# A change to a kernel

A Trainium2 kernel in raw Bass. Each change is traced through the code before it is run; then its result is given, and at the end why.

## The inputs

From the reference program:

~~~python
D_MODEL = 1024
BATCH = 1
SEQ = 128
DEPTH = 1
DEC_BATCH = 1
DEC_SEQ = 256
PAST_LEN = 128
GRID_W = 64
POOL_WIDTH = 512
POOL_GROUPS = 4
POOL_GROUP_DIM = POOL_WIDTH // POOL_GROUPS
POOL_WINDOWS = (2, 4, 8, 16)
MLSTM_HEADS = 4
MLSTM_HEAD_DIM = 128
MLSTM_WIDTH = MLSTM_HEADS * MLSTM_HEAD_DIM
MIX_WIDTH = POOL_WIDTH + MLSTM_WIDTH
N_DIR = 2
GATE_COLS = N_DIR * 2 * MLSTM_HEADS
IN_COLS = POOL_WIDTH + 4 * MLSTM_WIDTH + GATE_COLS
CHUNK = 64
N_EXPERTS = 64
TOP_K = 6
N_EXPERT_GROUPS = 8
TOPK_GROUPS = 4
EXPERT_DIM = 256
SHARED_DIM = 256
ROUTED_SCALE = 2.5
N_MOD = 6
EPS = 1e-6
kernel_name = "hybrid_pool_mlstm_moe_flow_step"
_drawn_inputs = setup_inputs
def setup_inputs(seed: int = 0) -> dict:
    key = jax.random.key(seed)
    ks = jax.random.split(key, 26)
    D = D_MODEL
    H, Dh = MLSTM_HEADS, MLSTM_HEAD_DIM
    def nrm(k, shape, s):
        return jax.random.normal(k, shape, jnp.float32) * s
    def gain(k):
        return 1.0 + nrm(k, (DEPTH, D), 0.05)
    b_i = nrm(ks[0], (DEPTH, N_DIR, 1, H), 0.1)
    b_f = 3.0 + 3.0 * jax.random.uniform(ks[1], (DEPTH, N_DIR, 1, H), jnp.float32)
    return {
        "x_prompt": nrm(ks[2], (BATCH, SEQ, D), 1.0),
        "x_sample": nrm(ks[3], (DEC_BATCH, DEC_SEQ, D), 1.0),
        "state_C": nrm(ks[4], (DEC_BATCH, DEPTH, N_DIR, H, Dh, Dh), 0.3),
        "state_n": nrm(ks[5], (DEC_BATCH, DEPTH, N_DIR, H, Dh), 0.3),
        "state_m": nrm(ks[6], (DEC_BATCH, DEPTH, N_DIR, H), 1.0),
        "c": nrm(ks[7], (DEC_BATCH, D), 1.0),
        "c_ctx": nrm(ks[8], (D,), 1.0),
        "w_ada": nrm(ks[9], (DEPTH, D, N_MOD * D), 0.5 * D ** -0.5),
        "b_ada": nrm(ks[10], (DEPTH, N_MOD * D), 0.1),
        "g_pre_mix": gain(ks[11]),
        "w_in": nrm(ks[12], (DEPTH, D, IN_COLS), D ** -0.5),
        "b_gate": jnp.concatenate([b_i, b_f], axis=2),
        "w_pool": nrm(ks[13], (DEPTH, POOL_GROUPS, POOL_GROUP_DIM, POOL_GROUP_DIM), POOL_GROUP_DIM ** -0.5),
        "pool_scale": 1.0 + nrm(ks[14], (DEPTH, POOL_WIDTH), 0.1),
        "w_out": nrm(ks[15], (DEPTH, MIX_WIDTH, D), MIX_WIDTH ** -0.5),
        "g_post_mix": gain(ks[16]),
        "g_pre_ffn": gain(ks[17]),
        "w_router": nrm(ks[18], (DEPTH, D, N_EXPERTS), D ** -0.5),
        "b_router": nrm(ks[19], (DEPTH, N_EXPERTS), 0.01),
        "w_expert_gu": nrm(ks[20], (DEPTH, N_EXPERTS, D, 2 * EXPERT_DIM), D ** -0.5),
        "w_expert_down": nrm(ks[21], (DEPTH, N_EXPERTS, EXPERT_DIM, D), EXPERT_DIM ** -0.5),
        "w_shared_gu": nrm(ks[22], (DEPTH, D, 2 * SHARED_DIM), D ** -0.5),
        "w_shared_down": nrm(ks[23], (DEPTH, SHARED_DIM, D), SHARED_DIM ** -0.5),
        "g_post_ffn": gain(ks[24]),
    }
def setup_inputs(seed=0):
    import zlib
    import numpy as np
    out = dict(_drawn_inputs(seed))
    spreads = {}
    factors = {'g_post_ffn': 4.048}
    for name, (base, spread) in spreads.items():
        noise = np.random.default_rng([zlib.crc32(name.encode()), seed]).standard_normal(out[name].shape)
        drawn = base * np.exp(spread * noise) if base else spread * noise
        out[name] = __import__('jax').numpy.asarray(drawn.astype(out[name].dtype))
    for name, factor in factors.items():
        out[name] = (out[name] * factor).astype(out[name].dtype)
    return out
~~~

## The kernel

This version passes the check below. Parts that the changes do not touch are left out, as marked.

~~~python
from contextlib import ExitStack
import numpy as np
import concourse.bass as bass
from concourse import mybir
P = 128
D = 1024
NC = D // P
T_CTX, T_LAT = 128, 256
T = T_CTX + T_LAT
NT = T // P
GRID_W = 64
WINDOWS = (2, 4, 8, 16)
# ... lines 13 to 28 left out
SLOTS = 5
PSLOTS = 4
RING = 8
BATCH = 4
FIXED = 6
# ... lines 34 to 42 left out
def blocks_of(rank):
    if rank < FIXED:
        return 2
    return 3 if rank < FIXED + TRIPLES else 1 if rank >= FIRST_SINGLE else 2
def plan():
    three = list(range(FIXED, FIXED + TRIPLES))
    two = list(range(FIXED + TRIPLES, FIRST_SINGLE))
# ... lines 50 to 54 left out
    groups = [[(r, 2) for r in range(f, f + 2)] for f in range(0, FIXED, 2)]
# ... lines 56 to 62 left out
    assert not three and not two and not one and len(groups) == FIXED // 2 + total
    out = []
    for g in groups:
        first, made = 0, []
        for r, n in g:
            assert n == blocks_of(r)
            made.append((r, first, n))
            first += n
        assert first == 4
        out.append(made)
    return out
PLAN = plan()
GROUPS = len(PLAN)
LOADS = [r for g in PLAN for r, _, _ in g]
BATCHES = [[0, 1, 2]] + [list(range(k, min(k + BATCH, GROUPS))) for k in range(3, GROUPS, BATCH)]
NB = len(BATCHES)
BATCH_OF = [(b, j) for b, groups in enumerate(BATCHES) for j in range(len(groups))]
ENDS = [groups[-1] + 1 for groups in BATCHES]
assert FIXED == 2 * len(BATCHES[0]) and SLOTS <= FIXED and sorted(LOADS) == list(range(NE)) and LOADS[:FIXED] == list(range(FIXED))
# ... lines 82 to 97 left out
def shape_constants():
# ... lines 99 to 109 left out
    c[:, C_KEY:C_END] = -np.arange(NE) + LIFT * (np.arange(NE) < FIXED)
# ... lines 111 to 117 left out
def pool_constants():
    c = np.zeros((P, len(WINDOWS), T_CTX + 2 * T_LAT), np.float32)
    for g, w in enumerate(WINDOWS):
# ... lines 121 to 125 left out
    def __init__(self, engine, semaphore, count=0):
        self.engine, self.semaphore, self.count = engine, semaphore, count
# ... lines 128 to 135 left out
def build_layer(nc, t_in, t_out):
    with ExitStack() as ctx:
# ... lines 138 to 150 left out
        def sem(name):
            return ctx.enter_context(nc.semaphore(name))
        w_gu, w_dn, w_lo, tail = [], [], [], []
        for s in range(PSLOTS):
            w_lo.append(at(f"w_lo{s}", [P, NC, 2 * F], cursor[0], F32R))
            w_gu.append(place(f"w_gu{s}", [P, NC, 2 * F]))
# ... lines 157 to 159 left out
        assert NB % 2 == 1
# ... lines 161 to 188 left out
        items = at("items", [P, 8], cursor[0] + 1920)
# ... lines 190 to 197 left out
        w_gu.append(at("w_gu4", [P, NC, 2 * F], Z + 24576))
        w_dn.append(at("w_dn4", [P, 2, D], Z + 40960))
        assert cursor[0] <= nc.sbuf_usable_end, (cursor[0], nc.sbuf_usable_end)
# ... lines 201 to 272 left out
        own_key = at("own_key", [NE, NE], BC + 22784)
        beaten = at("beaten", [NE, NE], BC + 23040)
        ranked = at("ranked", [NE, NE], BC + 23296)
        diag_s = at("diag_s", [NE, NE], BC + 23552)
        sum_sq = small[:, 0:3]
        rstd = small[:, 3:6]
        den = small[:, 6:9]
        rden = small[:, 9:12]
        wsum = small[:, 12:15]
        m0 = small[0:36, 15:16]
        b_gate = small[0:36, 16:18]
        pool_scale = small[:, 18:22]
        ct = small[:, 22:38].rearrange("p (m c) -> p m c", m=2)
        eps = small[:, 38:39]
        sum_sq2 = small[:, 40:43]
        rstd2 = small[:, 43:46]
        psum = ctx.enter_context(nc.psum_tensor("psum", [P, 8 * 512], F32))
        def bank(b, a=0, z=512):
            return psum[:, 512 * b + a:512 * b + z]
# ... lines 292 to 297 stand in the diff
        dn_used = [sem(f"dn_used{s}") for s in range(SLOTS)]
        out_sem, m_out = sem("out_sem"), sem("m_out")
        dve_own, act_own = sem("dve_own"), sem("act_own")
        q_in, sel_ready, ada_part, ada_summed = sem("q_in"), sem("sel_ready"), sem("ada_part"), sem("ada_summed")
        zeroed, sc_ready, sq_ready, xn_ready = sem("zeroed"), sem("sc_ready"), sem("sq_ready"), sem("xn_ready")
        mod_ready, modT_done, modT_ready = sem("mod_ready"), sem("modT_done"), sem("modT_ready")
        mod_a_ready, h1_act, h1_dve = sem("mod_a_ready"), sem("h1_act"), sem("h1_dve")
        wgp_ready, gates_done, z_done, z_act, z_dve = (
            sem("wgp_ready"), sem("gates_done"), sem("z_done"), sem("z_act"), sem("z_dve"))
        abs_ready, soft_ready, scans_ready, w_ready, nat_ready = (
            sem("abs_ready"), sem("soft_ready"), sem("scans_ready"), sem("w_ready"), sem("nat_ready"))
        gT_done, gT_ready, em_ready, ktok_done, ktok_ready = (
            sem("gT_done"), sem("gT_ready"), sem("em_ready"), sem("ktok_done"), sem("ktok_ready"))
        w_hi_ready, w_lo_ready, half_used = sem("w_hi_ready"), sem("w_lo_ready"), sem("half_used")
        th_ready, tl_ready, mhi_ready = sem("th_ready"), sem("tl_ready"), sem("mhi_ready")
        dT_done, dT_ready, yp_done, yp_ready = sem("dT_done"), sem("dT_ready"), sem("yp_done"), sem("yp_ready")
        st_done, nm_done, masked, e_ready, p_ready = (
            sem("st_done"), sem("nm_done"), sem("masked"), sem("e_ready"), sem("p_ready"))
        pv_read, state_done = sem("pv_read"), sem("state_done")
        pv_done, nd_ready, unit_ready, kw_ready, c_ready = (
            sem("pv_done"), sem("nd_ready"), sem("unit_ready"), sem("kw_ready"), sem("c_ready"))
        yml_ready, mT_done, mT_ready, mods_out, mods_final = (
            sem("yml_ready"), sem("mT_done"), sem("mT_ready"), sem("mods_out"), sem("mods_final"))
        bc_in = [sem("bc_ctx_in"), sem("bc_lat_in")]
        wo_done, msq, tn_ready, x1_ready, xsq, hp_ready, hi_ready, lo_ready = (
            sem("wo_done"), sem("msq"), sem("tn_ready"), sem("x1_ready"), sem("xsq"), sem("hp_ready"),
            sem("hi_ready"), sem("lo_ready"))
        h2T_done, h2T_ready = sem("h2T_done"), sem("h2T_ready")
        logit_done, prob_ready, emask_ready, pos_done, item_ready, tab_done, tab_ready = (
            sem("logit_done"), sem("prob_ready"), sem("emask_ready"), sem("pos_done"), sem("item_ready"),
            sem("tab_done"), sem("tab_ready"))
        beaten_ready, rank_done, order_item_ready, order_done, order_ready = (
            sem("beaten_ready"), sem("rank_done"), sem("order_item_ready"), sem("order_done"), sem("order_ready"))
        sh_gu_done = sem("sh_gu_done")
        silu_ready, a_ready, aT_done, actT_ready = (
            sem("silu_ready"), sem("a_ready"), sem("aT_done"), sem("actT_ready"))
        f_done, f_added = sem("f_done"), sem("f_added")
        oh_ready, slots_done, wsl_ready = sem("oh_ready"), sem("slots_done"), sem("wsl_ready")
        hgT_done, hgT_ready, ident_ready = sem("hgT_done"), sem("hgT_ready"), sem("ident_ready")
        iota_ready, x_saved, x_back = sem("iota_ready"), sem("x_saved"), sem("x_back")
        ohT_ready, yhi_ready, y_ready = sem("ohT_ready"), sem("yhi_ready"), sem("y_ready")
        grow2_ready, gate_out, gate_rows_in, total_done, fsq, y_out = (
            sem("grow2_ready"), sem("gate_out"), sem("gate_rows_in"), sem("total_done"),
            sem("fsq"), sem("y_out"))
# ... lines 342 to 344 left out
            engine.dma_start(mod_dram[m, first:end, :].rearrange("i (j x) -> j i x", j=4), modrow[m:m + 97:32, first:end, :])\
                .then_inc(semaphore, 16)
        def row_from_dram(engine, dst, m, first, semaphore):
            engine.dma_start(dst, mod_dram[m:m + 1, first:first + 2, :].rearrange("m i x -> m (i x)").broadcast_to([P, D]))\
                .then_inc(semaphore, 16)
        w_ada = t_in["w_ada"][0].rearrange("(p c) n -> p c n", c=NC)
        w_in = t_in["w_in"][0].rearrange("(c p) n -> p c n", p=P)
        w_out = t_in["w_out"][0].rearrange("(c p) n -> p c n", p=P)
        w_sgu = t_in["w_shared_gu"][0].rearrange("(p c) n -> p c n", c=NC)
        w_sdn = t_in["w_shared_down"][0].rearrange("(p j) n -> p j n", j=2)
        w_egu = t_in["w_expert_gu"][0].rearrange("e (p c) n -> e p c n", c=NC)
        w_edn = t_in["w_expert_down"][0].rearrange("e (p j) n -> e p j n", j=2)
        COL = {"u": 0, "q": MW, "k": 2 * MW, "v": 3 * MW, "o": 4 * MW}
        order = ["a0", "a1", "a2", "a3", "q", "a4", "a5", "k", "v", "a6", "a7", "o", "u", "a8", "a9",
                 "w0", "w1", "a10", "a11", "s"]
        chunk = {name: i for i, name in enumerate(order)}
        PRE = len(order) // PSLOTS
        assert len(order) % PSLOTS == 0 and chunk["s"] % PSLOTS == PSLOTS - 1
        def pre(s):
# ... lines 364 to 371 stand in the diff
                return w_ada[:, :, 512 * i:512 * (i + 1)]
            if name[0] == "w":
                i = int(name[1:])
                return w_out[:, :, 512 * i:512 * (i + 1)]
            if name == "s":
                return w_sgu
            return w_in[:, :, COL[name]:COL[name] + MW]
        def dn_base(s):
            return 1 if s == PSLOTS - 1 else 0
        z_units = ([("q", i) for i in range(H)] + [("k", i) for i in range(H)] + [("v", i) for i in range(NT)]
                   + [("o", i) for i in range(NT)] + [("u", i) for i in range(NT)])
        by_act = [n for n, (w, _) in enumerate(z_units) if w in "qko"]
        by_dve = [n for n, (w, _) in enumerate(z_units) if w in "vu"]
        ends = {n: w for n, (w, _) in enumerate(z_units) if n + 1 == len(z_units) or z_units[n + 1][0] != w}
        def wait_chunk(engine, name):
            engine.wait_ge(gu_used[chunk[name] % PSLOTS], chunk[name] // PSLOTS + 1)
        def wait_unit(engine, n):
            if n in ends:
                wait_chunk(engine, ends[n])
# ... lines 391 to 398 left out
        SPLIT = [(w, half) for w in ("q", "k", "v", "o", "u", "w0", "w1") for half in range(2)]
        PARTS = ((0, 2), (2, 4), (4, 8))
        def half_free(engine, k):
            if k >= 2:
                w, half = SPLIT[k - 2]
                if half == 0:
# ... lines 405 to 407 left out
        def low(engine, k):
            w, half = SPLIT[k]
            s = chunk[w] % PSLOTS
            cs = slice(4 * half, 4 * half + 4)
            engine.wait_ge(w_hi_ready, k + 1)
            engine.tensor_tensor(w_lo[s][:, cs, :], w_gu[s][:, cs, :], w_hi[half][:, :, :].bitcast(F32), ALU.subtract)\
# ... lines 414 to 420 left out
        def natural(d, tile):
            if d == 0:
                return slice(P * tile, P * tile + P)
            first = T_CTX - 1 if tile == 0 else T - 1 - P * (tile - 1)
            last = first - P
            return slice(first, last if last >= 0 else None, -1)
        def blocks(d):
            return [(0, 0), (1, 1), (1, 2) if d == 0 else (2, 1), (2, 2)]
        def products(t, n):
            h, d = divmod(n, 2)
            row = H * d + h
            if n >= 1:
                t.wait_ge(c_ready, n)
            for i in range(1, NT):
                ins = t.matmul(bank(7, DV * (i - 1), DV * i), qT[:, h, P * i:P * i + P], c0n[:, row, :],
                               start=True, stop=True)
            t.wait_ge(kw_ready, n + 1)
            t.matmul(bank(7, 2 * DV, 3 * DV), kw[n % 2][:, :], v1[:, 0, h, :], start=True, stop=True).then_inc(state_done, 1)
            t.wait_ge(p_ready, n + 1)
            if n >= 1:
                t.wait_ge(pv_read, 2 * n)
            pt = p_t[n % 2]
            bl = blocks(d)
            for qs in range(NT):
                mine = [b for b in range(4) if bl[b][1] == qs]
                for b in mine:
                    ins = t.matmul(bank(6, DV * qs, DV * (qs + 1)), pt[:, b, :], v1[:, bl[b][0], h, :],
# ... lines 448 to 455 stand in the diff
        assert all(len(groups) == BATCH for groups in BATCHES[1:])
        def chunks_of(k):
            b, j = BATCH_OF[k]
            if b == NB - 1 or (b == 0 and j == 0):
                return []
            return [(b + 1, c) for c in (range(4 * j - 4, 4 * j) if b == 0 else (2 * j, 2 * j + 1))]
        unit = [{(c, j): NC * j + c for c in range(NC) for j in range(3)},
                {(c, j): BATCH * c + j for c in range(NC) for j in range(BATCH)}]
        for b in range(1, NB - 1):
            unit.append({(2 * j + u, g): unit[b][4 * u + g, j] for j in range(BATCH) for u in range(2)
                         for g in range(len(BATCHES[b + 1]))})
        bits = hgT[:, :, :].rearrange("p (a b c d e) q -> p a b c d e q", a=2, b=2, c=2, d=2, e=2)
        def columns_of(b, c):
            first = unit[b][c, 0]
            steps = [unit[b][c, g] - first for g in (1, 2)]
            assert all(unit[b][c, g] == first + sum(d for n, d in enumerate(steps) if g >> n & 1)
                       for g in range(len(BATCHES[b])))
            if len(BATCHES[b]) == 3:
                return hgT[:, :, :].rearrange("p (g c) q -> p c g q", c=NC)[:, c, 0:3, :], False
            at_bit = [slice(None) if 1 << (4 - n) in steps else first >> (4 - n) & 1 for n in range(5)]
# ... lines 476 to 481 left out
        def _(sp):
            for i in range(NT):
                src = t_in["x_prompt"][0] if i == 0 else t_in["x_sample"][0, P * (i - 1):P * i, :]
                sp.dma_start(x[:, i, :], src).then_inc(x_in, 16)
            a7, o = chunk["a7"], chunk["o"]
            for name in order[:a7] + ["o", "a7"] + order[o + 1:]:
                i = chunk[name]
                s = i % PSLOTS
                if i >= PSLOTS:
                    sp.wait_ge(gu_used[s], i // PSLOTS)
                if name == "q":
                    sp.dma_start(w_gu[s][:, 0:NC // 2, :], chunk_source(name)[:, 0:NC // 2, :]).then_inc(q_in, 16)
                    sp.dma_start(w_gu[s][:, NC // 2:NC, :], chunk_source(name)[:, NC // 2:NC, :]).then_inc(gu_in[s], 16)
                    continue
                sp.dma_start(w_gu[s][:, :, :], chunk_source(name)).then_inc(gu_in[s], 16)
                if name == "s":
                    wait_chunk(sp, "w1")
                    sp.dma_start(w_dn[s][:, :, :], w_sdn).then_inc(dn_in[s], 16)
            for e in (0, 1, 2, 4, 3):
                if e < PSLOTS:
                    sp.wait_ge(gu_used[e], PRE)
                else:
                    sp.wait_ge(out_sem, 32)
                    sp.wait_ge(xsq, NT)
# ... lines 506 to 512 stand in the diff
            for k in range(GROUPS):
# ... lines 514 to 524 stand in the diff
                    sp.dma_start(w_dn[late][:, :, :], w_edn[late]).then_inc(dn_in[late], 16)
                for n, e in chosen_e.items():
                    s = n % SLOTS
                    sp.wait_ge(dn_used[s], n // SLOTS + dn_base(s))
                    sp.dma_start(w_dn[s][:, :, :], (w_edn[e:e + 1] if LOADS[n] < FIXED else w_edn[bass.ds(e, 1)]).rearrange("e p j n -> p (e j) n"))\
                        .then_inc(dn_in[s], 16)
            sp.wait_ge(hgT_done, NC * NB)
            sp.wait_ge(slots_done, GROUPS)
            sp.wait_ge(tab_ready, 1)
            sp.dma_start(x[:, :, :], x_dram).then_inc(x_back, 16)
            n_pairs = sp.value_load(table_e[0:1, N_TAB:N_TAB + 1], min_val=0, max_val=OVER_PAIRS)
            def over_pair(jj, q):
# ... lines 537 to 546 stand in the diff
                over_pair(0, 0)
            with sp.Else():
                sp.nop()
            with sp.If(n_pairs > 1):
                over_pair(0, 1)
                with sp.Fori(1, OVER_PAIRS // 2) as jj:
                    for q in range(2):
                        with sp.If(jj * 2 + q < n_pairs):
                            over_pair(jj, q)
                        with sp.Else():
                            sp.nop()
            with sp.Else():
                sp.nop()
            for i in range(NT):
                sp.wait_ge(y_out, i + 1)
                dst = t_out[0][0] if i == 0 else t_out[1][0, P * (i - 1):P * i, :]
                sp.dma_start(dst, x[:, i, :]).then_inc(out_sem, 16)
            sp.wait_ge(out_sem, 16 * (NT + 2))
            sp.wait_ge(m_out, 32)
        @block.scalar
        def _(a):
            own = Chain(a, act_own)
            a.wait_ge(zeroed, 1)
            for m, name in enumerate(("c_ctx", "c")):
                src = (t_in["c_ctx"] if m == 0 else t_in["c"][0]).rearrange("(p c) -> p c", c=NC)
                a.dma_start(ct[:, m, :], src).then_inc(ct_in, 16)
# ... lines 573 to 580 left out
            def high(k):
                w, half = SPLIT[k]
# ... lines 583 to 585 left out
                else:
                    a.wait_ge(gu_in[i % PSLOTS], 16 * (i // PSLOTS + 1))
                half_free(a, k)
                a.activation(w_hi[half][:, :, :], w_gu[i % PSLOTS][:, 4 * half:4 * half + 4, :], ACT.Copy)\
                    .then_inc(w_hi_ready, 1)
            high(0)
            def shifted(c):
                for m, (lo, hi) in enumerate(((0, T_CTX), (T_CTX, T))):
# ... lines 594 to 690 left out
            def exponentials(n):
# ... lines 692 to 700 left out
                for b, (ks, qs) in enumerate(blocks(d)):
                    src = em[d][:, qs, :] if ks == qs else bank(4 + d, P * qs, P * qs + P)
                    ins = a.activation(e_t[n % 2][:, b, :], src, ACT.Exp, bias=gT[:, 0, ks, row:row + 1])
# ... lines 704 to 731 left out
            def h2T_evac(i):
                for half in range(2):
                    a.wait_ge(h2T_done, 2 * i + half + 1)
                    a.activation(hT[:, 4 * half:4 * half + 4, P * i:P * i + P],
                                 bank(2 * i + half).rearrange("p (c t) -> p c t", c=4), ACT.Copy).then_inc(h2T_ready, 1)
# ... lines 737 to 763 left out
            h2T_evac(2)
            a.wait_ge(logit_done, 1)
            a.activation(s_prob[:, :, :], bank(6, 0, NT * NE).rearrange("p (i e) -> p i e", i=NT), ACT.Sigmoid)\
                .then_inc(prob_ready, 1)
            def actT_evac(count, dst):
                a.wait_ge(aT_done, count)
                a.activation(dst[:, :, :], bank(7, 0, F).rearrange("p (j s) -> p j s", j=2), ACT.Copy)\
                    .then_inc(actT_ready, 1)
            for i in range(NT):
                if i:
                    sh_silu(i)
                actT_evac(i + 1, actT_s)
            def hgT_evac(b, c):
                width = P * len(BATCHES[b])
                dst, high_first = columns_of(b, c)
                src = bank(c % 2, 0, width)
                if width == BATCH * P:
                    src = src.rearrange("p (h l q) -> p h l q" if high_first else "p (h l q) -> p l h q", h=2, l=2)
                else:
                    src = src.rearrange("p (g q) -> p g q", q=P)
# ... lines 784 to 794 stand in the diff
            a.wait_ge(gate_out, 32)
            for k in range(GROUPS):
                s_last, loads = load_wait(first_load[k + 1] - 1)
                chunks = chunks_of(k)
                gate(k, s_last, loads)
                for b, c in chunks[:4]:
                    hgT_evac(b, c)
                actT_evac(k + (NT + 1), actT)
                y_high(s_last, loads)
                for b, c in chunks[4:]:
# ... lines 805 to 811 stand in the diff
                        .then_inc(hgT_ready, 1)
                gate(p, 2 * q + 1, loads)
                actT_evac(p + (NT + 1), actT)
                y_high(2 * q + 1, loads)
            a.wait_ge(tab_ready, 1)
            n_pairs = a.value_load(table_e[0:1, N_TAB:N_TAB + 1], min_val=0, max_val=OVER_PAIRS)
            with a.If(n_pairs > 0):
                over(0, 0)
            with a.Else():
                a.nop()
            with a.If(n_pairs > 1):
                over(0, 1)
                with a.Fori(1, OVER_PAIRS // 2) as jj:
                    for q in range(2):
                        with a.If(jj * 2 + q < n_pairs):
                            over(jj, q)
                        with a.Else():
                            a.nop()
            with a.Else():
# ... lines 831 to 839 left out
        def _(v):
# ... lines 841 to 879 left out
            def shifted(c):
                for m, (lo, hi) in enumerate(((0, T_CTX), (T_CTX, T))):
# ... lines 882 to 896 left out
            def ada_sums(i, c_first=0, c_end=NC):
# ... lines 898 to 900 left out
                if c_first == 0:
                    v.wait_ge(gu_in[s], 16 * (n // PSLOTS + 1))
# ... lines 903 to 914 left out
                for c in range(c_first, c_end):
                    for m in range(2):
                        part = bank((4 if i == 4 else 6) + m)
                        out, w, k = part if c < NC - 1 else ada_acc[i][:, m, :], w_gu[s][:, c, :], scT[:, c, m:m + 1]
# ... lines 919 to 925 left out
                        ins.then_inc(*((gu_used[s], 1) if (c, m) == (NC - 1, 1) else (ada_part, 1)))
            v.wait_ge(gate_in, 16 * 5)
            for d in range(2):
                for g in range(2):
                    here = slice(64 * g + 32 * d, 64 * g + 32 * d + H)
                    there = slice(8 * d + 4 * g, 8 * d + 4 * g + H)
# ... lines 932 to 937 left out
            for b, dst in enumerate((g_in, g_lf)):
# ... lines 939 to 963 left out
            for n, rows in enumerate((g_u, g_b, g_t)):
# ... lines 965 to 1143 left out
            def f_first(i):
                for n in range(2):
                    if (i, n) != (NT - 1, 1):
                        v.wait_ge(f_done, 2 * i + n + 1)
                    else:
                        v.wait_ge(dn_used[PSLOTS - 1], 1)
# ... lines 1150 to 1169 left out
            own.link(v.tensor_reduce(items[0:NE, 0:1], own_key[:, :], AX.X, ALU.add))
            v.tensor_scalar(beaten[:, :], key[0:NE, :], items[0:NE, 0:1], None, ALU.is_lt).then_inc(beaten_ready, 1)
            def slots_of(e, weights, rows, column, first, width, after=None):
                own.add(v.tensor_copy(weights[:, :, 2 + 2 * column:4 + 2 * column],
                                      comb2[:, :, bass.ds(e, 1), :].rearrange("p i o w -> p i (o w)")))
                for i in range(NT):
                    dst = rows[:, i, first:first + width]
                    if after is None:
                        ins = v.tensor_scalar(dst, iota[:, 0:width], posm[:, i, bass.ds(e, 1)], None, ALU.is_equal)
                    else:
                        ins = v.tensor_scalar(dst, iota[:, 0:width], after, posm[:, i, bass.ds(e, 1)], ALU.add, ALU.is_equal)
# ... lines 1181 to 1183 left out
            def make_onehot(b, j):
# ... lines 1185 to 1188 left out
                for column, (r, first, n) in enumerate(PLAN[k]):
                    e = r if r < FIXED else v.value_load(table_e[0:1, r:r + 1], min_val=0, max_val=NE - 1)
# ... lines 1191 to 1196 left out
            def make_onehot_over(jj, q):
                for half in range(2):
                    item = jj * 4 + (2 * q + half)
                    e = v.value_load(table_e[0:1, bass.ds(item + NE, 1)], min_val=0, max_val=NE - 1)
                    ins = slots_of(e, token_w[:, 0, 0, :, :], onehot_over, half, CAP * half, CAP, rank0[:, bass.ds(item, 1)])
                    if half == 0:
                        own.add(ins)
                ins.then_inc(oh_ready, 1)
            def tokens_of(made, j, ring, parts):
# ... lines 1206 to 1208 left out
                for column, (first, end) in enumerate(parts):
                    q = slice(first, end)
# ... lines 1211 to 1231 left out
            own.link(v.tensor_reduce(items[0:NE, 1:2], ranked[:, :], AX.X, ALU.add))
            v.tensor_scalar(diag_s[:, :], ident[0:NE, 0:NE], items[0:NE, 1:2], None, ALU.mult).then_inc(order_item_ready, 1)
# ... lines 1234 to 1237 left out
            own.link(v.tensor_scalar(part[:, :], ranks_of, float(FIXED + TRIPLES), float(BLOCK), ALU.is_lt, ALU.mult))
            own.link(v.tensor_tensor(alloc[:, :], alloc[:, :], part[:, :], ALU.add))
            own.link(v.tensor_scalar(part[:, :], ranks_of, float(FIXED), -float(BLOCK), ALU.is_lt, ALU.mult))
# ... lines 1241 to 1247 left out
            def over_items():
# ... lines 1249 to 1258 left out
                own.link(v.tensor_reduce(items[:, 0:1], match2[:, :, :].rearrange("p r e -> p (r e)"), AX.X, ALU.add))
# ... lines 1260 to 1262 left out
                own.link(v.tensor_reduce(items[:, 1:2], match2[:, :, :].rearrange("p r e -> p (r e)"), AX.X, ALU.add))
                own.link(v.tensor_scalar(items[:, 1:2], items[:, 1:2], FAR, None, ALU.add))
                own.add(v.tensor_scalar(diag_e[:, :], ident[:, 0:N_OVER + 2], items[:, 0:1], None, ALU.mult))
                v.tensor_scalar(diag_r[:, :], ident[:, 0:N_OVER + 2], items[:, 1:2], None, ALU.mult).then_inc(item_ready, 1)
# ... lines 1267 to 1288 left out
            def over_count():
                own.link(v.tensor_scalar(match[0:1, 0, 0:OVER_PAIRS], const[0:1, C_IOTA:C_IOTA + OVER_PAIRS], 2.0,
                                         index[0:1, ROUNDS - 1, NE - 1:NE], ALU.mult, ALU.is_lt))
                own.link(v.tensor_reduce(items[0:1, 2:3], match[0:1, 0, 0:OVER_PAIRS], AX.X, ALU.add))
                by_parity = match[0:1, 0, 0:OVER_PAIRS].rearrange("p (n two) -> p two n", two=2)
                own.link(v.tensor_reduce(items[0:1, 3:5], by_parity, AX.X, ALU.add))
                own.link(v.tensor_tensor(items[0:1, 3:4], items[0:1, 3:4], items[0:1, 4:5], ALU.subtract))
                own.link(v.tensor_copy(table_e[0:1, N_TAB + 1:N_TAB + 2], items[0:1, 3:4]))
                v.tensor_copy(table_e[0:1, N_TAB:N_TAB + 1], items[0:1, 2:3]).then_inc(tab_ready, 1)
                v.wait_ge(tab_ready, 1)
            for k in range(GROUPS):
                b, j = BATCH_OF[k]
                nxt = found_after(k - 1) if k else None
                if nxt is not None:
                    for m, g in enumerate(BATCHES[nxt]):
# ... lines 1304 to 1326 left out
            def over(jj, q):
                p = jj * 2 + (GROUPS + q)
                own.count = jj * (2 * STEPS) + (count0 + q * STEPS)
                make_onehot_over(jj, q)
                tokens_of(p + 1, 0, q, HALVES)
                f_add(jj * 2 + (GROUPS + q - 1))
# ... lines 1333 to 1340 left out
            with v.If(n_pairs > 1):
                over(0, 1)
                with v.Fori(1, OVER_PAIRS // 2) as jj:
                    for q in range(2):
                        with v.If(jj * 2 + q < n_pairs):
                            over(jj, q)
# ... lines 1347 to 1366 left out
        def _(g):
            g.wait_ge(zeroed, 2)
            ada_rows = t_in["b_ada"][0].rearrange("(i j x) -> j i x", i=12, j=4)
            for m in range(2):
                g.dma_start(modrow[m:m + 97:32, :, :], ada_rows).then_inc(rows_in, 16)
                for n, name in enumerate(("g_pre_mix", "g_post_mix", "g_pre_ffn")):
                    g.dma_start(grow[m:m + 97:32, n, :, :], t_in[name][0].rearrange("(i j x) -> j i x", i=2, j=4))\
                        .then_inc(rows_in, 16)
            g.wait_ge(gu_in[3], 16)
# ... lines 1376 to 1389 left out
            for m in range(2):
                for k, first in enumerate((4, 8, 6)):
# ... lines 1392 to 1411 left out
        def _(t):
            def ada(i):
# ... lines 1414 to 1417 left out
                t.wait_ge(gu_in[s], 16 * (n // PSLOTS + 1))
# ... lines 1419 to 1422 left out
                for c in range(NC):
                    for j in range(4):
                        ins = t.matmul(bank(b, P * (i % 4), P * (i % 4) + P)[32 * j:32 * j + 32, :],
                                       scT[:, c, :], w_gu[s][:, c, P * j:P * j + P],
                                       start=(c == 0), stop=(c == NC - 1), tile_position=(0, 32 * j))
                ins.then_inc(gu_used[s], 1)
# ... lines 1429 to 1455 left out
            def z_chunk(w):
                units = [n for n, (name, _) in enumerate(z_units) if name == w]
                s = chunk[w] % PSLOTS
                for half in range(2):
                    t.wait_ge(w_lo_ready, SPLIT.index((w, half)) + 1)
                    if w == "q":
                        t.wait_ge(tl_ready, 1 if half == 0 else len(PARTS))
                    for n in units:
                        i = z_units[n][1]
                        prior = before(n)
                        if half == 0 and prior is not None:
# ... lines 1467 to 1470 left out
                        for j in range(4):
                            c = 4 * half + j
                            if n == 0 and c == PARTS[1][0]:
                                t.wait_ge(tl_ready, 2)
                            if w in "qk":
                                cols = slice(DH * i, DH * (i + 1))
                                ins = three(t, bank(z_bank(n), 0, T), (w_hi[half][:, j, cols], w_lo[s][:, c, cols]),
                                            (tT_hi[half][:, j, :], tT_lo[:, c, :]), c == 0, c == NC - 1)
                            else:
                                cols = slice(P * i, P * (i + 1))
                                ins = three(t, bank(z_bank(n)), (tT_hi[half][:, j, cols], tT_lo[:, c, cols]),
                                            (w_hi[half][:, j, :], w_lo[s][:, c, :]), c == 0, c == NC - 1)
                        if half:
                            ins.then_inc(gu_used[s] if n in ends else z_done, 1)
                    if half == 0:
# ... lines 1486 to 1523 left out
            def differences(g):
                if g >= 2:
                    t.wait_ge(dT_ready, g - 1)
                cols = slice(P * g, P * g + P)
# ... lines 1528 to 1555 left out
            def minus_maxima(n):
# ... lines 1557 to 1559 left out
                q = slice(32 * d, 32 * d + H)
# ... lines 1561 to 1575 left out
            def wo_step(n, half, i):
                s = chunk[f"w{n}"] % PSLOTS
                for j in range(4):
                    c = 4 * half + j
                    cols = slice(P * i, P * (i + 1))
                    ins = three(t, bank(2 * i + n), (tT_hi[half][:, j, cols], tT_lo[:, c, cols]),
                                (w_hi[half][:, j, :], w_lo[s][:, c, :]), c == 0, c == NC - 1)
                if half == 0 and i == NT - 1:
                    ins.then_inc(half_used, 1)
                elif half == 1 and i == NT - 1:
                    ins.then_inc(gu_used[s], 1)
                elif half == 1 and n == 1:
# ... lines 1588 to 1608 left out
            for step in range(3 * NT):
                (n, half), i = rest[step // NT], step % NT
                if step < NT:
                    t.wait_ge(mT_ready, i + 1)
                if i == 0:
                    t.wait_ge(w_lo_ready, SPLIT.index((f"w{n}", half)) + 1)
                wo_step(n, half, i)
# ... lines 1616 to 1622 left out
            def sh_gu(i, between=None):
                t.wait_ge(gu_in[s_sh], 16 * PRE)
                for c in range(NC):
                    if c % 4 == 0:
                        t.wait_ge(h2T_ready, 2 * i + c // 4 + 1)
                    if c == 4 and between is not None:
                        tokens_T(between)
                    ins = t.matmul(bank(SH_BANK[i]), hT[:, c, P * i:P * i + P], w_gu[s_sh][:, c, :],
                                   start=(c == 0), stop=(c == NC - 1))
                ins.then_inc(sh_gu_done if i < NT - 1 else gu_used[s_sh], 1)
            def transposes(count, src):
                t.wait_ge(a_ready, count)
                for j in range(2):
                    ins = t.transpose(bank(7, P * j, P * j + P), src[:, j, :], ident)
# ... lines 1637 to 1648 left out
            def sh_down(i):
                t.wait_ge(actT_ready, i + 1)
                t.wait_ge(dn_in[s_sh], 16)
                for n in range(2):
# ... lines 1653 to 1657 left out
                    ins.then_inc(f_done if (i, n) != (NT - 1, 1) else dn_used[s_sh], 1)
# ... lines 1659 to 1704 left out
                ins.then_inc(slots_done, 1)
            def batch_slots(b):
                for j, k in enumerate(BATCHES[b]):
                    slots(onehot[b % 2][:, :, P * j:P * j + P], token_w[:, b % 2, j, :, :], j, len(PLAN[k]))
            def combine(p, c, par):
                i, n = divmod(c, 2)
                t.wait_ge(f_added, p * 6 + (c + 5))
                for part in (y_hi, y_lo):
                    ins = t.matmul(bank(5 + n), onehotT[par][:, i, :], part[:, 512 * n:512 * (n + 1)],
                                   start=(part is y_hi), stop=(part is y_lo))
                ins.then_inc(f_done, 1)
            def tiles_of(group_slots, width):
                made = []
                for s, first, end in group_slots:
                    for col in range(first, end, width):
                        made.append((s, slice(col, col + width), col + width == end))
                return made
            def over_rows():
                t.wait_ge(item_ready, 1)
# ... lines 1724 to 1741 stand in the diff
                            ins = t.matmul(bank(3 + n)[rows, :], actT[:, j, rows], w_dn[s][:, j, 512 * n:512 * (n + 1)],
                                           start=(j == 0), stop=(j == 1), tile_position=(0, rows.start))
                            if n == 1 and j == 1 and last:
                                ins.then_inc(dn_used[s], 1)
            batch_slots(0)
            def combines(k):
                for c in range(6 if k else 0):
                    if c == 0:
                        t.wait_ge(y_ready, k)
                        t.wait_ge(ohT_ready, k)
                    yield combine(k - 1, c, (k + 1) % 2)
            for k in range(GROUPS):
                uses = [load_wait(first_load[k] + m) for m in range(len(PLAN[k]))]
                tiles = tiles_of([(s, BLOCK * f, BLOCK * (f + n)) for (s, _), (_, f, n) in zip(uses, PLAN[k])],
                                 2 * BLOCK if all(n == 2 for _, _, n in PLAN[k]) else BLOCK)
                b, j = BATCH_OF[k]
                t.wait_ge(hgT_ready, NC * (b + 1))
                gate_up(tiles, lambda c: hgT[:, unit[b][c, j], :], uses)
                chunks = chunks_of(k)
# ... lines 1761 to 1767 left out
                else:
                    for m, c in chunks:
                        for some in (range(0, NT), range(NT, 2 * NT)):
                            gather(m, c, some)
                            next(outputs, None)
                    if not chunks:
                        for u in range(4):
                            next(outputs, None)
                if k == 0:
                    sh_down(2)
                transposes(k + (NT + 1), act)
                for u in range(2):
                    next(outputs, None)
                down(k, tiles, uses)
                for m, c in chunks[4:]:
                    gather(m, c)
                if k == OVER_STEP + 1:
                    over_rows()
                if found_after(k) is not None:
# ... lines 1787 to 1793 stand in the diff
                slots(onehot_over, token_w[:, 0, 0, :, :], 0, 2)
                t.wait_ge(hgT_ready, p * 2 + (NC * NB - 2 * GROUPS))
                for c in range(NC):
                    for i in range(NT):
                        for part in (h_hi, h_lo):
                            ins = t.matmul(bank(c // 4, P * (c % 4), P * (c % 4) + P), part[:, i, c, :], onehot_over[:, i, :],
                                           start=(i == 0 and part is h_hi), stop=(i == NT - 1 and part is h_lo))
                    if c % 4 == 3:
                        ins.then_inc(hgT_done, 1)
                t.wait_ge(y_ready, p)
                t.wait_ge(ohT_ready, p)
                for c in range(6):
                    combine(jj * 2 + (GROUPS + q - 1), c, (GROUPS + q - 1) % 2)
                t.wait_ge(hgT_ready, p * 2 + (NC * NB - 2 * GROUPS + 2))
                gate_up(tiles, lambda c: hgT_over[:, c, :], uses)
                transposes(p + (NT + 1), act)
                down(p, tiles, uses)
            def total_so_far(c):
                i, n = divmod(c, 2)
                t.matmul(bank(c), ident, f_acc[:, i, 512 * n:512 * (n + 1)], start=True, stop=False)
# ... lines 1814 to 1837 left out
            with t.Else():
                odd = t.value_load(table_e[0:1, N_TAB + 1:N_TAB + 2], min_val=0, max_val=1)
                over(0, 0)
                with t.If(n_pairs > 1):
                    over(0, 1)
                    with t.Fori(1, OVER_PAIRS // 2) as jj:
                        for q in range(2):
                            with t.If(jj * 2 + q < n_pairs):
                                over(jj, q)
# ... lines 1847 to 1862 left out
def kernel(**inputs):
# ... lines 1864 to 1871 left out
    for key, a in arrays.items():
        t_in[key[3:]] = nc.dram_tensor(key, a.shape, mybir.dt.from_np(a.dtype), kind="ExternalInput").ap()
    t_out = [nc.dram_tensor(f"out_{i}", shape, F32, kind="ExternalOutput").ap() for i, shape in enumerate(_OUTS)]
# ... lines 1875 to 1877 left out
~~~

## The check

Each version is built for the chip and then run in the instruction-level simulator with its race detector on. The run must end, and the outputs must be finite and agree with the reference within bounds. A version can fail by a data race, a semaphore race, a deadlock, NaN or inf, wrong values, a read of memory that it has not written, or a refusal by the build. The simulator fills memory that was never written with NaN and refuses most reads of bytes that still belong to an earlier tile. The race detector takes semaphore waits and drains, with what follows from them, as order. Queue order serves between TensorE's matmuls and transposes, except in the row-tile case below; on another engine it does not order a compute instruction's write after an earlier compute instruction's read, whatever the distance. It also counts as data races, when nothing orders them, two engines on one PSUM bank and 32-partition quadrant, reads included; two matmuls from different row tiles of one tiling mode into one bank and quadrant; and two Pool instructions in which different Q7 cores both read or both write the same 16 partitions, the cores being counted from each operand's start partition. A wait on an engine's compute instruction covers its earlier compute instructions. Most reads of SBUF or PSUM bytes last written under another tensor's name are refused, padding included.

## Change 1, to the kernel above

~~~diff
--- before.py
+++ after.py
@@ -292,6 +292,7 @@
         x_in, ct_in, const_in = sem("x_in"), sem("ct_in"), sem("const_in")
         rows_in, gate_in, pool_in = sem("rows_in"), sem("gate_in"), sem("pool_in")
         state_in, router_in, grow2_in = sem("state_in"), sem("router_in"), sem("grow2_in")
+        gu_first = [sem(f"gu_first{s}") for s in range(SLOTS)]
         gu_in = [sem(f"gu_in{s}") for s in range(SLOTS)]
         dn_in = [sem(f"dn_in{s}") for s in range(SLOTS)]
         gu_used = [sem(f"gu_used{s}") for s in range(SLOTS)]
@@ -364,8 +365,7 @@
             return PRE if s < PSLOTS else 0
         def loads_of(s):
             return len(range(s, NE, SLOTS))
-        OVER_LOADS = PRE + loads_of(0)
-        assert all(pre(s) + loads_of(s) == OVER_LOADS for s in range(4))
+        assert all(pre(s) == PRE and loads_of(s) == loads_of(0) for s in range(4))
         def chunk_source(name):
             if name[0] == "a" and name != "a":
                 i = int(name[1:])
@@ -448,8 +448,11 @@
                                    start=(b == mine[0]), stop=(b == mine[-1]))
             ins.then_inc(pv_done, 1)
         def load_wait(n):
-            return n % SLOTS, pre(n % SLOTS) + 1 + n // SLOTS
+            return n % SLOTS, 1 + n // SLOTS
         first_load = [sum(len(g) for g in PLAN[:k]) for k in range(GROUPS + 1)]
+        HALF = (slice(0, NC // 2), slice(NC // 2, NC))
+        def gu_half(s, h):
+            return gu_first[s] if h is HALF[0] else gu_in[s]
         def refills(k):
             return [n + SLOTS for n in range(first_load[k], first_load[k + 1]) if n + SLOTS < NE]
         OVER_STEP = BATCHES[NB - 2][0]
@@ -506,7 +509,8 @@
                     sp.wait_ge(h2T_done, 2 * NT)
                     sp.wait_ge(hi_ready, NT)
                     sp.wait_ge(lo_ready, NT)
-                sp.dma_start(w_gu[e][:, :, :], w_egu[e]).then_inc(gu_in[e], 16)
+                for h in HALF:
+                    sp.dma_start(w_gu[e][:, h, :], w_egu[e, :, h, :]).then_inc(gu_half(e, h), 16)
                 if not dn_base(e):
                     sp.dma_start(w_dn[e][:, :, :], w_edn[e]).then_inc(dn_in[e], 16)
             sp.wait_ge(order_ready, 1)
@@ -514,11 +518,13 @@
                 chosen_e = {n: LOADS[n] if LOADS[n] < FIXED else
                             sp.value_load(table_e[0:1, LOADS[n]:LOADS[n] + 1], min_val=0, max_val=NE - 1)
                             for n in refills(k)}
-                for n, e in chosen_e.items():
-                    s = n % SLOTS
-                    sp.wait_ge(gu_used[s], pre(s) + n // SLOTS)
-                    sp.dma_start(w_gu[s][:, :, :], (w_egu[e:e + 1] if LOADS[n] < FIXED else w_egu[bass.ds(e, 1)]).rearrange("e p c n -> p (e c) n"))\
-                        .then_inc(gu_in[s], 16)
+                for half, h in enumerate(HALF):
+                    for n, e in chosen_e.items():
+                        s = n % SLOTS
+                        sp.wait_ge(gu_used[s], pre(s) + (2 * (n // SLOTS) - 1 + half))
+                        src = w_egu[e:e + 1, :, h, :] if LOADS[n] < FIXED else w_egu[bass.ds(e, 1), :, h, :]
+                        sp.dma_start(w_gu[s][:, h, :], src.rearrange("e p c n -> p (e c) n"))\
+                            .then_inc(gu_half(s, h), 16)
                 if k == 0:
                     late = PSLOTS - 1
                     sp.wait_ge(dn_used[late], dn_base(late))
@@ -537,10 +543,11 @@
                 for half in range(2):
                     s = 2 * q + half
                     e = sp.value_load(table_e[0:1, bass.ds(jj * 4 + (NE + s), 1)], min_val=0, max_val=NE - 1)
-                    sp.wait_ge(gu_used[s], jj + OVER_LOADS)
-                    sp.dma_start(w_gu[s][:, :, :], w_egu[bass.ds(e, 1)].rearrange("e p c n -> p (e c) n"))\
-                        .then_inc(gu_in[s], 16)
-                    sp.wait_ge(dn_used[s], jj + (OVER_LOADS - PRE + dn_base(s)))
+                    sp.wait_ge(gu_used[s], jj * 2 + (PRE + 2 * loads_of(s)))
+                    for h in HALF:
+                        sp.dma_start(w_gu[s][:, h, :], w_egu[bass.ds(e, 1), :, h, :].rearrange("e p c n -> p (e c) n"))\
+                            .then_inc(gu_half(s, h), 16)
+                    sp.wait_ge(dn_used[s], jj + (loads_of(s) + dn_base(s)))
                     sp.dma_start(w_dn[s][:, :, :], w_edn[bass.ds(e, 1)].rearrange("e p j n -> p (e j) n"))\
                         .then_inc(dn_in[s], 16)
             with sp.If(n_pairs > 0):
@@ -784,11 +791,11 @@
                 a.wait_ge(hgT_done, NC * b + c + 1)
                 a.activation(dst, src, ACT.Copy).then_inc(hgT_ready, 1)
             def gate(p, s_last, loads):
-                a.wait_ge(gu_used[s_last], loads)
+                a.wait_ge(gu_used[s_last], loads * 2 + pre(s_last))
                 a.wait_ge(a_ready, p + NT)
                 a.activation(sil[:, :], bank(2, 0, F), ACT.Silu).then_inc(silu_ready, 1)
             def y_high(s_last, loads):
-                a.wait_ge(dn_used[s_last], loads + (dn_base(s_last) - pre(s_last)))
+                a.wait_ge(dn_used[s_last], loads + dn_base(s_last))
                 a.activation(y_hi[:, :], bank(3, 0, 1024), ACT.Copy).then_inc(yhi_ready, 1)
             for c in range(NC):
                 hgT_evac(0, c)
@@ -805,7 +812,7 @@
                     hgT_evac(b, c)
             def over(jj, q):
                 p = jj * 2 + (GROUPS + q)
-                loads = jj + (OVER_LOADS + 1)
+                loads = jj + (loads_of(0) + 1)
                 for n in range(2):
                     a.wait_ge(hgT_done, p * 2 + (NC * NB - 2 * GROUPS + n + 1))
                     a.activation(hgT_over[:, 4 * n:4 * n + 4, :], bank(n).rearrange("p (c s) -> p c s", c=4), ACT.Copy)\
@@ -1724,18 +1731,22 @@
                 t.matmul(bank(7, 256, 256 + N_OVER + 2), ones, diag_e[:, :], start=True, stop=True)
                 t.matmul(bank(7, 384, 384 + N_OVER + 2), ones, diag_r[:, :], start=True, stop=True).then_inc(tab_done, 1)
             def gate_up(tiles, column, uses):
-                for s, loads in uses:
-                    t.wait_ge(gu_in[s], loads * 16)
                 for c in range(NC):
+                    if c % (NC // 2) == 0:
+                        for s, loads in uses:
+                            if c == 0:
+                                t.wait_ge(gu_first[s], loads * 16)
+                            else:
+                                t.wait_ge(gu_in[s], loads * 16 + 16 * pre(s))
                     for s, rows, last in tiles:
                         ins = t.matmul(bank(2)[rows, :], column(c)[:, rows], w_gu[s][:, c, :],
                                        start=(c == 0), stop=(c == NC - 1), tile_position=(0, rows.start))
-                        if c == NC - 1 and last:
+                        if c in (NC // 2 - 1, NC - 1) and last:
                             ins.then_inc(gu_used[s], 1)
             def down(p, tiles, uses):
                 t.wait_ge(actT_ready, p + (NT + 1))
                 for s, loads in uses:
-                    t.wait_ge(dn_in[s], (loads + (dn_base(s) - pre(s))) * 16)
+                    t.wait_ge(dn_in[s], (loads + dn_base(s)) * 16)
                 for n in range(2):
                     for j in range(2):
                         for s, rows, last in tiles:
@@ -1787,7 +1798,7 @@
                     batch_slots(found_after(k))
             def over(jj, q):
                 p = jj * 2 + (GROUPS + q)
-                loads = jj + (OVER_LOADS + 1)
+                loads = jj + (loads_of(0) + 1)
                 uses = [(2 * q, loads), (2 * q + 1, loads)]
                 tiles = tiles_of([(2 * q, 0, CAP), (2 * q + 1, CAP, P)], CAP)
                 t.wait_ge(oh_ready, p + (NB + 1 - GROUPS))
~~~

### Trace

1. The hunks, in order.
- Semaphores: five new ones, `gu_first[0..4]`.
- `OVER_LOADS` goes away; the assert now compares `pre(s)` and `loads_of(s)` for slots 0 to 3.
- `load_wait` returns `1 + n // SLOTS`, without `pre`. `HALF` and `gu_half` are new.
- SP first loads: two DMAs per slot, on chunks 0:4 and 4:8 of `w_gu[e]`.
- SP refills: half 0 of every refill of group k, then half 1, with new `gu_used` thresholds.
- SP `over_pair`: a new threshold, two half DMAs, and `dn_used` rewritten.
- ACT `gate` and `y_high`: rewritten thresholds. ACT `over`: `loads` changes.
- PE `gate_up`: waits at c = 0 and c = 4, increments at c = 3 and c = 7. PE `down` and `over`: rewritten counts.

2. Semaphore total. Counting the printed `sem(...)` names gives about 138, and five more make about 143. The Trainium skill's overview page gives 256 per NeuronCore. Some of the 256 on the core are reserved, and names in left-out lines cannot be counted. No tensor is added, so space does not change.

3. Constants. `order` has 20 names and PSLOTS = 4, so PRE = 5, with `pre(s)` = 5 for s = 0..3 and 0 for s = 4. `loads_of(0)` covers 0, 5, ..., 60, which is 13; `loads_of(3)` covers 3, ..., 63, also 13; slots 1 and 2 end at 61 and 62, also 13. The assert holds. Slot 4 has 12 loads and takes no part in the overflow path.

4. Helper and slices. `gu_half` tests `h is HALF[0]`. Each caller iterates over `HALF` itself, so the identity holds, giving `gu_first` for chunks 0:4 and `gu_in` for 4:8. Both names are set in `build_layer` before the engine bodies run.

5. Are the new DMA operands legal? `w_egu[e, :, h, :]` is [128, 4, 512], and so is `w_gu[e][:, h, :]`. For the dynamic form, `w_egu[bass.ds(e, 1), :, h, :]` is [1, 128, 4, 512], rearranged with `(e c)`. Could that merge fail on a sliced c? The e step is 128·8·512 elements and the c step is 512. Before the change, e also had a step other than 8·512, and the merge rests on e having size 1 in both forms. The slice brings no new condition. The inner run of 4·512 elements stays contiguous, and dim 0 is the partition on the SBUF side. This closes.

6. First loads. For e = 0, SP waits `gu_used[0] >= 5`, the last preparatory use, then issues both halves. `gu_first[0]` goes 0 to 16. `gu_in[0]` goes from 80 to 96: q is split with its first half on `q_in`, so slot 0 still received five increments of 16. For e = 4 the older waits (`out_sem`, `xsq`, `h2T_done`, `hi_ready`, `lo_ready`) stand before both halves. `gu_first[4]` = 16 and `gu_in[4]` = 16.

7. PE group 0: loads 0 and 1, `uses` = [(0, 1), (1, 1)]. At c = 0 the waits are `gu_first[0] >= 16` and `gu_first[1] >= 16`. At c = 4 they are `gu_in[0] >= 16 + 80 = 96` and the same for slot 1. Those are the sums of step 6. For slot 4, `gu_in[4] >= 16 + 0`. Chunk c = 4..7 is read only after the second wait and chunk c = 0..3 only after the first, so each half has its own completed DMA before its first read.

8. Releases. `if c in (NC // 2 - 1, NC - 1) and last` fires at c = 3 and c = 7, once per load each, since `last` holds only for the tile ending at `end`. With group 0, `gu_used[0]` goes 5, 6, 7. A three-block load has three tiles of one block; the marked one is the third, after the other two at the same c. Could the c = 3 release leave a first-half read in flight? The Trainium skill's PSUM page states that matmuls start and complete in program order, so the marked matmul covers every earlier read of chunks 0..3 of that slot.

9. Refill thresholds. Load 5 is slot 0 with n // 5 = 1. Half 0 waits 5 + (2 − 1 + 0) = 6, half 1 waits 7. Those are the values of step 8. A middle load, 32, is slot 2 with m = 6: half 0 waits 5 + 11 = 16, half 1 waits 17. After six earlier loads the count is 5 + 12 = 17, with 16 at the c = 3 release of the sixth. Slot 4, load 9: half 0 waits 1, half 1 waits 2. Last load, 63, is slot 3 with m = 12: 28 and 29, against 5 + 24 = 29. All agree. While PE still reads chunks 4..7, the half-0 DMA writes only 0..3; the bytes are disjoint.

10. Can two DMAs be in flight on one semaphore, which the Trainium skill's DMA page warns against? `gu_first[0]` for load 5 is issued after `gu_used[0] >= 6`, which PE reaches only after it waited for `gu_first[0] >= 16`. `gu_in[0]` for load 5 follows `gu_used[0] >= 7`, after the wait for 96. For s = 0..3 the first expert use of `gu_in[s]` follows `gu_used[s] >= 5`, after the preparatory chunks landed. Each count has one DMA outstanding.

11. Could the new SP order deadlock? In iteration k SP waits for the c = 3 releases of all group k's loads, then the c = 7 releases, then `dn_used`. A group has at most four loads, so load l of group k was refilled while SP handled load l − 5, in an earlier group. PE's c = 4 wait in group k therefore never depends on an SP instruction behind SP's wait for group k. For k = 0 the refills are loads 5 and 6. The `late` load waits `dn_used[3] >= 1` from `sh_down(2)`, which PE runs after `gate_up` of group 0, and `down(1)` then finds it. The cycle does not close.

12. ACT. `a.wait_ge(gu_used[s_last], loads * 2 + pre(s_last))`: for k = 0, slot 1, loads = 1 gives 7, the c = 7 release, not the c = 3 one. Slot `s_last` is last in `uses`, so its final tile is this group's last write to bank 2 and the activation cannot meet this group's `gate_up` writes there. For load 63 it is 13·2 + 5 = 31 = 5 + 26. `y_high` waits `loads + dn_base(s_last)`; the old form added `pre` in `loads` and subtracted it, so the number is unchanged. Likewise in `down`: slot 3, first load, (1 + 1)·16 = 32, the shared weights plus one expert.

13. Overflow pairs. `loads = jj + 14`. SP waits `jj * 2 + (5 + 26)`: 31 at jj = 0, the value after 13 loads; 33 at jj = 1, after one overflow load. PE waits `gu_first >= 224 = 14·16` and `gu_in >= 224 + 80 = 304 = (5 + 14)·16`. ACT waits 14·2 + 5 = 33, the second release. At jj = 1 these are 240, 320 and 35. SP's down wait is `jj + (13 + dn_base(s))`, the old 18 − 5 + base. The `tiles` call makes one tile of CAP columns per slot, with `last` true, so two releases per load occur here too. Expressions such as `loads * 2 + pre` have the form of `p * 6 + (c + 5)`, already used with register values.

14. Other users. The DVE and PE lines left out around the group loop could read `gu_used` or call `load_wait`; they are not shown and the verdict does not rest on them. Printed waits on `gu_used` outside the expert part use `wait_chunk` with values at most 5, met before any doubled increment. The wait inside the bank 2 accumulation adds no access: rows keep `start=(c == 0)`, and the tiles are column tiles at `(0, rows.start)`.

15. Weighing. No fault was found. The riskiest new access is the half-0 refill DMA into `w_gu[s][:, 0:4, :]` while PE still works on that slot; it is closed by the wait `pre(s) + (2 * (n // SLOTS) - 1 + half)` matching the c = 3 release. Thresholds agree for first, middle, last and overflow loads, and no wait cycle appears. The forecast is that the version passes, with a small remainder for lines not printed.

Verdict before the run: it passes the check (chance of passing: 91 in 100).

### Result

The version passed the check. It also gave the right result on a Trainium2 chip.

## Why change 1 passed

A near version failed with a semaphore race:

~~~text
SemaphoreRace: PE (I-8481) waits for semaphore $109 gu_in0 >= 96, which can be met by SP (I-224) (incremented it to 96) and also by SP (I-225) (incremented it to 112): on hardware the wait may pass after either.
~~~

From that version to this one:

~~~diff
--- before.py
+++ after.py
@@ -293,4 +293,5 @@
         rows_in, gate_in, pool_in = sem("rows_in"), sem("gate_in"), sem("pool_in")
         state_in, router_in, grow2_in = sem("state_in"), sem("router_in"), sem("grow2_in")
+        gu_first = [sem(f"gu_first{s}") for s in range(SLOTS)]
         gu_in = [sem(f"gu_in{s}") for s in range(SLOTS)]
         dn_in = [sem(f"dn_in{s}") for s in range(SLOTS)]
@@ -451,4 +452,6 @@
         first_load = [sum(len(g) for g in PLAN[:k]) for k in range(GROUPS + 1)]
         HALF = (slice(0, NC // 2), slice(NC // 2, NC))
+        def gu_half(s, h):
+            return gu_first[s] if h is HALF[0] else gu_in[s]
         def refills(k):
             return [n + SLOTS for n in range(first_load[k], first_load[k + 1]) if n + SLOTS < NE]
@@ -508,5 +511,5 @@
                     sp.wait_ge(lo_ready, NT)
                 for h in HALF:
-                    sp.dma_start(w_gu[e][:, h, :], w_egu[e, :, h, :]).then_inc(gu_in[e], 16)
+                    sp.dma_start(w_gu[e][:, h, :], w_egu[e, :, h, :]).then_inc(gu_half(e, h), 16)
                 if not dn_base(e):
                     sp.dma_start(w_dn[e][:, :, :], w_edn[e]).then_inc(dn_in[e], 16)
@@ -521,5 +524,6 @@
                         sp.wait_ge(gu_used[s], pre(s) + (2 * (n // SLOTS) - 1 + half))
                         src = w_egu[e:e + 1, :, h, :] if LOADS[n] < FIXED else w_egu[bass.ds(e, 1), :, h, :]
-                        sp.dma_start(w_gu[s][:, h, :], src.rearrange("e p c n -> p (e c) n")).then_inc(gu_in[s], 16)
+                        sp.dma_start(w_gu[s][:, h, :], src.rearrange("e p c n -> p (e c) n"))\
+                            .then_inc(gu_half(s, h), 16)
                 if k == 0:
                     late = PSLOTS - 1
@@ -543,5 +547,5 @@
                     for h in HALF:
                         sp.dma_start(w_gu[s][:, h, :], w_egu[bass.ds(e, 1), :, h, :].rearrange("e p c n -> p (e c) n"))\
-                            .then_inc(gu_in[s], 16)
+                            .then_inc(gu_half(s, h), 16)
                     sp.wait_ge(dn_used[s], jj + (loads_of(s) + dn_base(s)))
                     sp.dma_start(w_dn[s][:, :, :], w_edn[bass.ds(e, 1)].rearrange("e p j n -> p (e j) n"))\
@@ -1731,5 +1735,8 @@
                     if c % (NC // 2) == 0:
                         for s, loads in uses:
-                            t.wait_ge(gu_in[s], loads * 32 + 16 * (pre(s) - (c == 0)))
+                            if c == 0:
+                                t.wait_ge(gu_first[s], loads * 16)
+                            else:
+                                t.wait_ge(gu_in[s], loads * 16 + 16 * pre(s))
                     for s, rows, last in tiles:
                         ins = t.matmul(bank(2)[rows, :], column(c)[:, rows], w_gu[s][:, c, :],
~~~

The easiest place to break is PE's c = 0 wait in `gate_up`, which must prove that chunks 0:4 landed while the DMA for chunks 4:8 may still be in flight. `t.wait_ge(gu_first[s], loads * 16)` does this because `gu_half` gives each half its own semaphore.

In the near version both halves incremented `gu_in[e]`. At slot 0, load 1, the c = 0 wait was 1·32 + 16·(5 − 1) = 96. The message names two SP increments for it, to 96 and to 112: the two half loads, issued back to back. The deciding rule is the message's, that such a wait may pass after either. The Trainium skill's DMA page supports it for the chip: a DMA's completion arrives as +1 from each engine it uses, so two DMAs in flight can mix their counts, and it asks for one semaphore per in-flight slot.

Now `gu_first[0]` is 16 after the first half, and `gu_in[0]` goes from 80 to 96 by the second half alone. Reuse is safe too: load 5's halves wait for `gu_used[0]` 6 and 7, which PE reaches only after passing its waits on the previous half loads. ACT needs 2 + 5 = 7, the final release, before reading bank 2.

The trace in hindsight. The forecast was right. Steps 7 and 10 decided it: 16 on `gu_first[0]`, 96 on `gu_in[0]`, and one DMA outstanding on each count, which is the property the near version lacked. One sentence of step 14 is false in a detail: SP's preparatory loads also wait on `gu_used` directly, by `sp.wait_ge(gu_used[s], i // PSLOTS)`, and not through `wait_chunk`. Its values are at most 4, so the conclusion that these waits are met before any doubled increment stands. Step 5 inferred the merge of `e` and `c` from the size-1 dim and the builder's behaviour; the build's success settles it. Step 2's total and step 14's users of `gu_used` or `load_wait` rested partly on left-out lines; the passing check settles that the build had enough semaphores and that no such user failed on the run's path. Whether the input reached the overflow pairs of step 13 is not shown by the result, so those counts rest on the arithmetic.

To carry over. When one load is split into two DMAs so that compute can start on the first part, check that each part's completion has its own semaphore, or that the second's increments are ordered after the first's completion or after the wait on the first; then recount every threshold on the load and release semaphores.
